# A change to a kernel

A Trainium2 kernel in raw Bass. Each change is traced through the code before it is run; then its result is given, and at the end why.

## The inputs

From the reference program:

~~~python
D_MODEL = 1024
BATCH = 1
SEQ = 1024
DEPTH = 2
DEC_BATCH = 1
DEC_SEQ = 32
PAST_LEN = 256
CHUNK = 64
N_EVEN = (DEPTH + 1) // 2
N_ODD = DEPTH // 2
EPS = 1e-6
A_CHUNK = 128
A_GROUPS = 4
A_WIDTH = D_MODEL
A_GROUP_DIM = A_WIDTH // A_GROUPS
B_HEAD_DIM = 64
B_WIDTH = D_MODEL
B_HEADS = B_WIDTH // B_HEAD_DIM
B_GROUPS = 2
B_STATE = 128
B_CONV = 4
B_CONV_DIM = B_WIDTH + 2 * B_GROUPS * B_STATE
SSD_BLOCK = 128
C_HEADS = 8
C_HEAD_DIM = D_MODEL // C_HEADS
C_WIDTH = C_HEADS * C_HEAD_DIM
Q_BLOCK = 128
EVEN_IN = 3 * A_WIDTH + B_WIDTH + B_CONV_DIM + B_HEADS
EVEN_SPLITS = (A_WIDTH, 2 * A_WIDTH, 3 * A_WIDTH, 3 * A_WIDTH + B_WIDTH, 3 * A_WIDTH + B_WIDTH + B_CONV_DIM)
ODD_IN = 4 * C_WIDTH + C_HEADS
ODD_SPLITS = (C_WIDTH, 2 * C_WIDTH, 3 * C_WIDTH, 4 * C_WIDTH)
kernel_name = "hybrid_stream_gmlp_ssd_fox_step"
~~~

The reference program's inputs, by name, type and shape:

~~~text
x_prompt: float32 [1, 1024, 1024]
x_sample: float32 [1, 32, 1024]
cache_fox_k: float32 [1, 1, 256, 8, 128]
cache_fox_v: float32 [1, 1, 256, 8, 128]
cache_fox_logf: float32 [1, 1, 256, 8]
state_ssd: float32 [1, 1, 16, 64, 128]
state_conv: float32 [1, 1, 3, 1536]
norm_pre: float32 [2, 1024]
norm_post: float32 [2, 1024]
w_in_even: float32 [1, 1024, 5648]
w_out_even: float32 [1, 2048, 1024]
gmlp_ws: float32 [1, 4, 128, 128]
gmlp_bs: float32 [1, 4, 128]
gmlp_gv: float32 [1, 4, 256]
ssd_conv_w: float32 [1, 1536, 4]
ssd_conv_b: float32 [1, 1536]
ssd_dt_bias: float32 [1, 16]
ssd_a_log: float32 [1, 16]
ssd_d: float32 [1, 16]
ssd_norm_g: float32 [1, 1024]
w_in_odd: float32 [1, 1024, 4104]
fox_b_forget: float32 [1, 8]
w_out_odd: float32 [1, 1024, 1024]
fox_gq: float32 [1, 128]
fox_gk: float32 [1, 128]
~~~

## The kernel

This version passes the check below. Parts that the changes do not touch are left out, as marked.

~~~python
import concourse.bass as bass
from concourse import mybir
from contextlib import ExitStack, contextmanager
f32 = mybir.dt.float32
f32r = mybir.dt.float32r
ALU = mybir.AluOpType
ACT = mybir.ActivationFunctionType
AX = mybir.AxisListType
P = 128
D = 1024
KT = D // P
SEQ, DEC = 1024, 32
TOK = SEQ + DEC
NB = SEQ // P
CH = TOK // 3
PAST = 256
EPS = 1e-6
EVEN_IN, XBC0, DT0 = 5648, 4096, 5632
XBC_TILES = 12
HEADS_B, GROUPS_B, HP = 16, 2, 64
# ... lines 21 to 24 left out
PADW = 3 + SEQ + 3 + DEC
CONVW = PADW - 3
SAMP = 3 + SEQ + 3
KEYS = SEQ + PAST + DEC
NEG = -30000.0
NEGBIG = -1e30
W_BC, W_DT, W_XZ, W_V, W_UZ, W_OE, W_F, W_QKVZ, W_OO, W_END = 0, 4, 5, 21, 29, 45, 61, 62, 94, 102
PRE0, POST0, PRE1, POST1, GSSD, CONVB, GQ, GK, CTX = 0, 8, 16, 24, 32, 40, 52, 53, 54
N_ROWS = CTX + 36
QUADS = [(0, 4, P), (4, 4, P), (8, 1, DEC)]
def tile_no(first, per, t):
    return first, per, t
def times(w, k, add):
    first, per, t = w
    return first * k + add + per * k * t
def loads_of_slot(w):
    first, per, t = w
    if per == 1:
        assert isinstance(t, int)
        first, t = first + t, 0
    return 16 * (first // 2 + 1) + 16 * (per // 2) * t
def slot(w):
    first, per, t = w
    return (first + (t if per == 1 else 0)) % 2
class Order:
# ... lines 50 to 55 left out
    def fence(self):
        self.eng.wait_ge(self.sem, self.base + self.n)
    @contextmanager
    def loop(self, start, end, per):
        before = self.base + self.n
        with self.eng.Fori(start, end) as t:
            self.base, self.n = before - per * start + per * t, 0
            yield t
            assert self.n == per, f"the loop's body counts {self.n}, not {per}"
        self.base, self.n = before + per * (end - start), 0
def hybrid_trunk(nc, x_prompt, x_sample, cache_k, cache_v, cache_logf, state_ssd, state_conv,
# ... lines 67 to 74 left out
    def S(name):
        if name not in sems:
            sems[name] = ctx.enter_context(nc.semaphore(name))
        return sems[name]
    base = (nc.sbuf_base + 63) // 64 * 64
    end = nc.sbuf_usable_end
    BIG = KT * TOK * 4
    A_H, A_R3 = 0, 2 * BIG
    A_R4 = A_R3 + 8 * 9 * P * 4
    A_R5 = A_R4 + BIG
    A_W = A_R5 + BIG
# ... lines 86 to 92 left out
    class Region:
        def __init__(self, offset, limit):
            self.at, self.limit = offset, limit
        def __call__(self, name, shape, dt=f32):
            t = at(name, self.at, shape, dt)
            size = 4
            for s in shape[1:]:
                size *= s
            self.at += (size + 31) // 32 * 32
            assert self.at <= self.limit, (name, self.at - self.limit)
            return t
    HH = at("HH", A_H, [P, KT, TOK], f32r)
    HL = at("HL", A_H + BIG, [P, KT, TOK], f32r)
# ... lines 106 to 110 left out
    IDENT = const("IDENT", [P, P])
    ONES = const("ONES", [P, P])
    COLS = const("COLS", [P, N_ROWS])
    CONVW_SB = const("CONVW", [P, XBC_TILES, TAPS])
    DCOL = const("DCOL", [P, 8])
    small = const("small", [P, 64])
    SS, MS, RT, RR = small[:, 0:9], small[:, 9:18], small[:, 18:27], small[:, 27:36]
    DTB, AL, EAL, BF = small[:, 36:37], small[:, 37:38], small[:, 38:39], small[:, 39:40]
# ... lines 119 to 127 left out
    CT = r("CT", [P, 2, TOK])
    BTOK = r("BTOK", [P, 2, 9, P])
    CBT = r("CBT", [P, 2, 9, P])
    m_at = r.at
    M = r("M", [P, 2, 9, P])
    BT = at("BT", m_at, [P, 2, TOK])
    ACSROW = r("ACSROW", [HEADS_B, TOK])
    XR = r("XR", [P, PADW])
    ACC = r("ACC", [P, CONVW])
    rows_at = r.at
# ... lines 138 to 143 stand in the diff
    r = Region(c_phase, end - base)
    MASKT = r("MASKT", [P, P])
    CST = r("CST", [P, 6, XBC_TILES])
    SEL = r("SEL", [HEADS_B, 2, P])
    DECB = r("DECB", [P, HEADS_B, 9])
    DECR = r("DECR", [HEADS_B, HEADS_B, 9])
    TOKQ = r("TOKQ", [P, 4, 9, HEADS_B])
# ... lines 151 to 161 stand in the diff
    YA = at("YA", A_R3, [P, 8, 9 * P])
    r = Region(A_R4, A_R5)
    VG = r("VG", [P, TOK])
    GVB = r("GVB", [P, A_GROUPS, 2 * P])
    vs_at = r.at
    SQV = r("SQV", [P, 9, 2 * P])
# ... lines 168 to 209 left out
    PB = [ctx.enter_context(nc.psum_tensor(f"PB{i}", [P, 512], f32)) for i in range(8)]
# ... lines 211 to 219 left out
    def norm_chunk(n):
        c = n % 3
        if n < 3:
            return [(slice(0, CH), QT[:, c * CH:(c + 1) * CH])]
        if c < 2:
            return [(slice(0, CH), KALL[:, c * CH:(c + 1) * CH])]
        return [(slice(0, SEQ - 2 * CH), KALL[:, 2 * CH:SEQ]), (slice(SEQ - 2 * CH, CH), KALL[:, SEQ + PAST:KEYS])]
# ... lines 227 to 232 stand in the diff
        def load_w(w, src, cols=P):
            if not isinstance(w[2], int) or w[0] + w[1] * w[2] >= 2:
                sp.wait_ge(S("w_low"), times(w, 1, -1))
            sp.dma_start(WRAW[:, slot(w), :, 0:cols], src).then_inc(S(f"w_raw{slot(w)}"), 16)
        def even(col, n=P):
            return w_even[:, :, bass.ds(col, n)]
        for i, (src, rows) in enumerate([
# ... lines 240 to 247 left out
            sp.dma_start(ROWS[rows[0]:rows[0] + rows[1], :], src).then_inc(S("rows_in"), 16)
# ... lines 249 to 254 left out
        sp.dma_start(CONVW_SB[:, :, :], conv_w[0].rearrange("(t p) k -> p t k", p=P)).then_inc(S("par_in"), 16)
        sp.dma_start(DTB[0:HEADS_B, :], dt_bias[0].unsqueeze(1)).then_inc(S("par_in"), 16)
        sp.dma_start(AL[0:HEADS_B, :], a_log[0].unsqueeze(1)).then_inc(S("par_in"), 16)
        sp.dma_start(BF[0:HEADS_C, :], b_forget[0].unsqueeze(1)).then_inc(S("par_in"), 16)
        for j in range(1, 4):
            load_w(tile_no(W_BC, 1, j), even(XBC0 + (8 + j) * P))
        load_w(tile_no(W_DT, 1, 0), even(DT0, HEADS_B), HEADS_B)
        def states_out(t):
            sp.wait_ge(S("fs_out"), t + 1)
            for j, dst in enumerate((ssd_prompt, ssd_sample)):
                sp.dma_start(dst[0, 0].rearrange("(t h) p n -> t (h p) n", h=2)[t], FSO[:, j, :]) \
                    .then_inc(S("ssd_stored"), 16)
        def pair_loads(t):
            load_w(tile_no(W_XZ, 2, t), even(XBC0 + P * t))
            load_w(tile_no(W_XZ + 1, 2, t), even(3 * D + P * t))
            if not isinstance(t, int) or t > 0:
                sp.wait_ge(S("si_used"), t)
            sp.dma_start(SI[:, :], state_ssd[0, 0].rearrange("(t h) p n -> t (h p) n", h=2)[t]) \
                .then_inc(S("si_in"), 16)
        pair_loads(0)
        with sp.Fori(1, 8) as t:
            pair_loads(t)
            states_out(t - 1)
        load_w(tile_no(W_V, 1, 0), even(D))
        load_w(tile_no(W_V, 1, 1), even(D + P))
        states_out(7)
        sp.wait_ge(S("cso"), 1)
        for j, dst in enumerate((conv_prompt, conv_sample)):
            for q in range(3):
                sp.dma_start(dst[0, 0, q].rearrange("(t p) -> t p", p=P),
                             CSO[(3 * j + q) * XBC_TILES:(3 * j + q + 1) * XBC_TILES, :]).then_inc(S("conv_stored"), 16)
        sp.wait_ge(S("yb"), 8)
        sp.wait_ge(S("y_turn"), 24)
        sp.dma_start(GVB[:, :, :].rearrange("p g k -> p (g k)"),
                     gmlp_gv[0:1].rearrange("a g k -> a (g k)").broadcast_to([P, D])).then_inc(S("gv_in"), 16)
# ... lines 290 to 359 left out
        turn_moves(6, last=True)
        turn_moves(7, project=False)
# ... lines 362 to 372 left out
    def _(pool):
        order = Order(pool, S("pool_order"))
        def split_low(w):
            pool.wait_ge(S("w_high"), times(w, 1, 1))
            if not isinstance(w[2], int) or w[0] + w[1] * w[2] >= 2:
                pool.wait_ge(S("p_chunk"), times(w, 3, -3))
            pool.tensor_tensor(WL[:, slot(w), :, :], WRAW[:, slot(w), :, :], WH[:, slot(w), :, :].bitcast(f32),
                               ALU.subtract).then_inc(S("w_low"), 1)
        def split_lows(ws):
            for w in ws:
                split_low(w)
        order(pool.memset(IDENT[:, :], 0.0))
        order.fence()
        order(pool.affine_select(out=IDENT[:, :], in_=IDENT[:, :], compare_op=ALU.not_equal, fill=1.0, base=0,
                                 pattern=[[-1, P]], channel_multiplier=1))
        order(pool.memset(MASKT[:, :], 0.0))
# ... lines 389 to 399 stand in the diff
        with pool.Fori(0, 8) as n:
            split_lows([tile_no(W_OE + j, 2, n) for j in range(2)])
        split_low(tile_no(W_F, 1, 0))
        pool.wait_ge(S("h1_lo"), 8)
        order(pool.memset(MASKD[:, :], 0.0))
        order.fence()
# ... lines 406 to 409 left out
        def turn_parts(p):
            def squares(n):
                pool.wait_ge(S(f"c_read{n % 3}"), times(tile_no(W_QKVZ - 8 + (Q_ if n < 3 else K_), 4, p), 1, 1))
                if n == 0:
                    wait(pool, "n_done", 2 * p)
# ... lines 415 to 439 left out
    def _(pe):
        def mm(out, lhsT, rhs, start=True, stop=True):
            return pe.matmul(out, lhsT, rhs, start=start, stop=stop)
        def turn(out, in_):
            n = in_.shape[0]
            return pe.transpose(out, in_, IDENT[0:n, 0:n])
# ... lines 446 to 448 left out
        def project_chunk(w, u, c, hi, lo, start=True, stop=True, ready=None, ks=range(KT)):
            if c == 0:
                pe.wait_ge(S("w_low"), times(w, 1, 1))
            if start and not (isinstance(u[2], int) and u[0] + u[1] * u[2] == 0):
                pe.wait_ge(S(f"c_read{c}"), times(u, 1, 0))
            cols = slice(c * CH, (c + 1) * CH)
            for k in ks:
                if ready:
                    pe.wait_ge(S(ready), k + 1)
                wh, wl = WH[:, slot(w), k, :], WL[:, slot(w), k, :]
                mm(PB[c][:, 0:CH], wh, hi[:, k, cols], start=start and k == 0, stop=False)
                mm(PB[c][:, 0:CH], wh, lo[:, k, cols], start=False, stop=False)
                last = mm(PB[c][:, 0:CH], wl, hi[:, k, cols], start=False, stop=stop and k == KT - 1)
            if ks[-1] == KT - 1:
                last.then_inc(S("p_chunk"), 1)
        def project(w, u, hi, lo, start=True, stop=True, ready=None):
            for c in range(3):
                project_chunk(w, u, c, hi, lo, start, stop, ready if c == 0 else None)
# ... lines 467 to 470 left out
        turn(PB[3][:, P:P + 8], DEXP[:, :, :].rearrange("t j p -> t (j p)")).then_inc(S("rows_turn"), 1)
        pe.wait_ge(S("cols"), 1)
        for q, (b0, nb, rows) in enumerate(QUADS):
            pe.wait_ge(S("xn"), b0 + nb)
            for k in range(KT):
                i = q * KT + k
                if i >= 4:
                    pe.wait_ge(S("h_lo"), i - 3)
                for j in range(nb):
# ... lines 480 to 486 stand in the diff
        for g in range(GROUPS_B):
            for b0, nb, rows in QUADS:
                for what in range(2):
                    if n >= 3:
                        pe.wait_ge(S("cb_read"), n - 2)
                    bank = PB[5 + n % 3]
                    for j in range(nb):
                        cols = slice((b0 + j) * P, (b0 + j) * P + rows)
# ... lines 495 to 499 left out
                    n += 1
        pe.wait_ge(S("dt_rows"), 1)
        for i, row in enumerate((RW[0], RW[2], RW[3], ACSROW)):
            for b in range(NB + 1):
                out = PB[3] if i < 3 else PB[4]
                o = (i * 9 if i < 3 else 0) + b
# ... lines 506 to 577 stand in the diff
            vt = [tile_no(W_V + j, 2, i) for j in range(2)]
            project(vt[0], vt[0], HH, HL)
            project(vt[1], vt[1], HH, HL)
            pe.wait_ge(S("v_tok"), 6 * i)
            pe.wait_ge(S("cso"), 1)
            for j, src in enumerate((VG, UG)):
                pe.wait_ge(S("c_read2"), times(vt[j], 1, 1))
# ... lines 585 to 593 left out
        for n in range(6):
# ... lines 595 to 598 left out
            mm(PB[(3, 4, 5, 6, 7, 3)[n]][:, 0:CH], ONES[:, :], RSY[:, g, c * CH:(c + 1) * CH]).then_inc(S("gs_mm"), 1)
# ... lines 600 to 653 left out
        for b in range(NB + 1):
            cols = slice(SEQ + PAST, KEYS) if b == NB else span(b)
# ... lines 656 to 667 left out
        def nf_rows(h, c, bank):
            cols = slice(c * 512, min(KEYS, c * 512 + 512))
# ... lines 670 to 781 left out
        turn_steps(7, project=False)
# ... lines 783 to 792 left out
        for k in range(8):
            pe.wait_ge(S("x2"), k + 1)
            for q, (b0, nb, rows) in enumerate(QUADS):
                if k >= 2:
                    pe.wait_ge(S("y_tok"), 3 * (k - 2) + q + 1)
                bank, off = ((3, 4, 5), (6, 7, 0))[k % 2][q], 0
# ... lines 799 to 803 left out
    def _(act):
        def copy(out, in_, scale=1.0):
            return act.activation(out, in_, ACT.Copy, scale=scale)
        order = Order(act, S("act_order"))
        def split_high(w):
            act.wait_ge(S(f"w_raw{slot(w)}"), loads_of_slot(w))
            if not isinstance(w[2], int) or w[0] + w[1] * w[2] >= 2:
                act.wait_ge(S("p_chunk"), times(w, 3, -3))
            copy(WH[:, slot(w), :, :], WRAW[:, slot(w), :, :]).then_inc(S("w_high"), 1)
        def read_chunks(w, outs, func=ACT.Copy, rows=P):
            for c in range(3):
                act.wait_ge(S("p_chunk"), times(w, 3, c + 1))
                for i, (cols, out) in enumerate(outs[c]):
                    last = act.activation(out, PB[c][0:rows, cols], func)
                last.then_inc(S(f"c_read{c}"), 1)
        def whole(t, rows=P):
            return [[(slice(0, CH), t[0:rows, c * CH:(c + 1) * CH])] for c in range(3)]
        def parted(t, prompt0, sample0):
            two = SEQ - 2 * CH
            return [[(slice(0, CH), t[:, prompt0:prompt0 + CH])],
                    [(slice(0, CH), t[:, prompt0 + CH:prompt0 + 2 * CH])],
                    [(slice(0, two), t[:, prompt0 + 2 * CH:prompt0 + SEQ]),
                     (slice(two, CH), t[:, sample0:sample0 + DEC])]]
# ... lines 827 to 846 left out
        for q, (b0, nb, rows) in enumerate(QUADS):
            for k in range(KT):
                i = q * KT + k
                act.wait_ge(S("x_t"), i + 1)
                act.activation(HH[:, k, b0 * P:b0 * P + nb * rows], PB[3 + i % 4][:, 0:nb * rows], ACT.Copy,
                               scale=COLS[:, PRE0 + k:PRE0 + k + 1]).then_inc(S("h_hi"), 1)
        def conv_silu(n, out):
            act.wait_ge(S("conv"), n + 1)
            order(act.activation(out[:, 0:SEQ], ACC[:, 0:SEQ], ACT.Silu))
            act.activation(out[:, SEQ:TOK], ACC[:, SEQ + 3:CONVW], ACT.Silu).then_inc(S("conv_act"), 1)
        for j in range(4):
            w = tile_no(W_BC, 1, j)
            if j > 0:
                act.wait_ge(S("conv"), j)
            read_chunks(w, parted(XR, 3, SAMP))
            split_high(tile_no(W_BC, 1, j + 2))
            conv_silu(j, (BT, CT)[j // 2][:, j % 2, :])
# ... lines 864 to 869 stand in the diff
                for what in range(2):
                    act.wait_ge(S("cb_mm"), n + 1)
                    width = rows if what == 0 else P
                    dst = (CBT, BTOK)[what][0:rows, g, b0:b0 + nb, 0:width]
# ... lines 874 to 890 stand in the diff
        order(copy(TOKQ[:, 0:3, 0:NB, :], b3[:, :, 0:NB, :]))
        order(copy(TOKQ[0:DEC, 0:3, NB, :], b3[0:DEC, :, NB, :]))
# ... lines 893 to 928 stand in the diff
        act.wait_ge(S("y_turn"), 24)
        def roots(src, name, at_count, done):
            act.wait_ge(S(name), at_count)
            act.activation(src, src, ACT.Sqrt).then_inc(S(done), 1)
        def inverse_root(x, done):
            order(act.activation(x, x, ACT.Ln))
            order.fence()
            act.activation(x, x, ACT.Exp, scale=-0.5).then_inc(S(done), 1)
# ... lines 937 to 951 left out
        for k in range(8):
            act.wait_ge(S("yb_x"), k + 1)
            copy(HH[:, k, :], HX[:, k, :]).then_inc(S("hi"), 1)
        act.wait_ge(S("ya"), 8)
        for k in range(8):
            copy(YAH[:, k, :], YA[:, k, 0:TOK]).then_inc(S("ya_hi"), 1)
        with order.loop(0, 8, 0) as n:
            w0, w1 = tile_no(W_OE, 2, n), tile_no(W_OE + 1, 2, n)
# ... lines 960 to 974 left out
        read_chunks(tile_no(W_F, 1, 0), whole(FW[0], HEADS_C), rows=HEADS_C)
        split_high(tile_no(W_F + 2, 1, 0))
        log1p_exp_steps(HEADS_C, FW[2][:, :], FW[3][:, :], FW[4][:, :], FW[5][:, :], "fc", 1)
        def turn_steps(t, attend=True, project=True):
            p = t + 1
            two = SEQ - 2 * CH
            def read(i):
# ... lines 982 to 984 left out
                cols = slice(c * CH, (c + 1) * CH)
# ... lines 986 to 999 left out
                    act.wait_ge(S("c_read2"), times(tile_no(W_QKVZ - 8 + Z_, 4, p), 1, 1))
# ... lines 1001 to 1010 left out
            def probs_read(b):
                blocks = b + 1 if b < NB else 3
                for g in range(0, blocks, 4):
# ... lines 1014 to 1020 left out
                    else:
                        src = bank[:, 0:3 * P].rearrange("p (b l) -> p b l", l=P)
# ... lines 1023 to 1025 left out
            for i in range(STEPS):
# ... lines 1027 to 1060 left out
                if attend and i <= NB:
                    act.wait_ge(S("sm"), 9 * t + i + 1)
                    rows = sample_rows(i)
                    width = PAST + DEC if i == NB else (i + 1) * P
# ... lines 1065 to 1074 left out
        turn_steps(7, project=False)
# ... lines 1076 to 1091 left out
        for k in range(8):
            for q, (b0, nb, rows) in enumerate(QUADS):
                bank, off = ((3, 4, 5), (6, 7, 0))[k % 2][q], 0
# ... lines 1095 to 1100 left out
    def _(dve):
        order = Order(dve, S("dve_order"))
        def tt(out, a, b, op):
            return dve.tensor_tensor(out, a, b, op)
        def ts(out, a, s1, s2, op0, op1=ALU.bypass):
            return dve.tensor_scalar(out, a, s1, s2, op0, op1) if s2 is not None else \
                dve.tensor_scalar(out, a, s1, None, op0)
        def stt(out, a, s, b, op0, op1):
            return dve.scalar_tensor_tensor(out=out, in0=a, scalar=s, in1=b, op0=op0, op1=op1)
# ... lines 1110 to 1125 left out
        for q, (b0, nb, rows) in enumerate(QUADS):
            for k in range(KT):
                i = q * KT + k
                cols = slice(b0 * P, b0 * P + nb * rows)
# ... lines 1130 to 1132 left out
        def conv(n, tile, w):
            dve.wait_ge(S("c_read2"), times(w, 1, 1))
            if not isinstance(n, int) or n > 0:
                dve.wait_ge(S("conv_act"), n)
            past = COLS[:, CTX:CTX + 36].rearrange("p (r t) -> p r t", t=XBC_TILES)
            order(dve.tensor_copy(XR[:, 3 + SEQ:SAMP], past[:, :, tile]))
            order(dve.tensor_copy(CST[:, 0:3, tile], XR[:, SEQ:SEQ + 3]))
            order(dve.tensor_copy(CST[:, 3:6, tile], XR[:, SAMP + DEC - 3:SAMP + DEC]))
            order.fence()
            taps = CONVW_SB[:, tile, :]
            order(ts(ACC[:, :], XR[:, 0:CONVW], taps[:, 0:1], COLS[:, CONVB:CONVB + XBC_TILES][:, bass.ds(tile, 1)],
                     ALU.mult, ALU.add))
            for k in range(1, TAPS):
                order.fence()
                ins = stt(ACC[:, :], XR[:, k:k + CONVW], taps[:, k:k + 1], ACC[:, :], ALU.mult, ALU.add)
                if k < TAPS - 1:
                    order(ins)
            ins.then_inc(S("conv"), 1)
        dve.wait_ge(S("par_in"), 64)
        dve.wait_ge(S("p_chunk"), 1)
# ... lines 1153 to 1155 left out
        def log1p_exp(raw, bias, x, neg, e, w1, lg, c, name, first):
            order(ts(x, raw, bias, None, ALU.add))
            order.fence()
            order(ts(neg, x, -1.0, None, ALU.mult))
            order.fence()
            tt(neg, x, neg, ALU.min).then_inc(S(name), 1)
            dve.wait_ge(S(name + "_a"), 1)
# ... lines 1163 to 1175 stand in the diff
        log1p_exp(RW[4][:, :], DTB[0:HEADS_B, :], RW[0][:, :], RW[5][:, :], RW[6][:, :], RW[1][:, :], RW[2][:, :],
                  RW[7][:, :], "dtc", 1)
        order(stt(RW[0][:, :], RW[0][:, :], 0.0, RW[2][:, :], ALU.max, ALU.add))
        order.fence()
        dve.wait_ge(S("dtc_a"), 3)
        order(ts(RW[6][:, :], RW[0][:, :], EAL[0:HEADS_B, :], -1.0, ALU.mult, ALU.mult))
# ... lines 1182 to 1190 left out
        tt(RW[5][:, SEQ:TOK], ACSROW[:, TOK - 1:TOK].broadcast_to([HEADS_B, DEC]), ACSROW[:, SEQ:TOK], ALU.subtract) \
            .then_inc(S("dtc"), 1)
        dve.wait_ge(S("dtc_a"), 4)
        order(tt(RW[2][:, :], RW[5][:, :], RW[0][:, :], ALU.mult))
        one = IDENT[0:HEADS_B, 0:HEADS_B].unsqueeze(2)
        order(tt(DECR[:, :, 0:NB], one.broadcast_to([HEADS_B, HEADS_B, NB]),
                 RW[3][:, P - 1:SEQ:P].unsqueeze(1).broadcast_to([HEADS_B, HEADS_B, NB]), ALU.mult))
        tt(DECR[:, :, NB:NB + 1], one,
# ... lines 1199 to 1284 stand in the diff
        dve.wait_ge(S("yb"), 8)
        order(dve.memset(V[:, :, NB * P:], 0.0))
        order(dve.memset(RSY[:, :, :], 0.0))
        order.fence()
        dve.wait_ge(S("gv_in"), 48)
        for g in range(GROUPS_B):
            with order.loop(2 * g, 2 * g + 2, 9) as i:
# ... lines 1292 to 1304 left out
                ts(GSM[:, 2, 0:9], GSM[:, 0, 0:9], 1.0 / (2 * P), EPS, ALU.mult, ALU.add).then_inc(S("v_ms"), 1)
                for j in range(2):
                    yb = YB[:, 2 * i + j, :]
                    order(tt(TMP[:, :], yb, yb, ALU.mult))
                    order.fence()
                    tt(RSY[:, g, :], RSY[:, g, :], TMP[:, :], ALU.add).then_inc(S("y_sq"), 1)
# ... lines 1311 to 1371 left out
            dve.wait_ge(S("c_read2"), times(tile_no(W_OE, 1, n), 1, 1))
# ... lines 1373 to 1499 left out
        turn_steps(7, project=False)
# ... lines 1501 to 1504 left out
            dve.wait_ge(S("c_read2"), times(tile_no(W_OO - 8, 1, n), 1, 1))
# ... lines 1506 to 1538 left out
~~~

## The check

Each version is built for the chip and then run in the instruction-level simulator with its race detector on. The run must end, and the outputs must be finite and agree with the reference within bounds. A version can fail by a data race, a semaphore race, a deadlock, NaN or inf, wrong values, a read of memory that it has not written, or a refusal by the build. The simulator fills memory that was never written with NaN and refuses most reads of bytes that still belong to an earlier tile. The race detector takes semaphore waits and drains, with what follows from them, as order. Queue order serves between TensorE's matmuls and transposes, except in the row-tile case below; on another engine it does not order a compute instruction's write after an earlier compute instruction's read, whatever the distance. It also counts as data races, when nothing orders them, two engines on one PSUM bank and 32-partition quadrant, reads included; two matmuls from different row tiles of one tiling mode into one bank and quadrant; and two Pool instructions in which different Q7 cores both read or both write the same 16 partitions, the cores being counted from each operand's start partition. A wait on an engine's compute instruction covers its earlier compute instructions. Most reads of SBUF or PSUM bytes last written under another tensor's name are refused, padding included.

## Change 1, to the kernel above

~~~diff
--- before.py
+++ after.py
@@ -138,6 +138,7 @@
     XC = r("XC", [P, TOK])
     XD = r("XD", [P, 9, P])
     XW = r("XW", [P, 9, P])
+    YF = XD[:, :, :].rearrange("p b d -> p (b d)")[:, 0:TOK]
     YT = XW
     ST = r("ST", [P, 9, P])
     rows_end = r.at
@@ -151,11 +152,10 @@
     FS = r("FS", [P, 2, P])
     FSO = r("FSO", [P, 2, P])
     SI = r("SI", [P, P])
-    ZS = r("ZS", [P, TOK])
     CSO = r("CSO", [6 * XBC_TILES, P])
     r = Region(rows_at, rows_end)
     RW = [r(f"DTROW{i}", [HEADS_B, TOK]) for i in range(4)]
-    r = Region(A_R5, A_W)
+    r = Region(A_R5 + 4 * TOK * 4, A_W)
     RW += [r(f"DTROW{i}", [HEADS_B, TOK]) for i in range(4, 8)]
     YB = at("YB", A_R5, [P, 8, TOK])
     V = at("V", A_R3, [P, 8, 9 * P])
@@ -227,6 +227,9 @@
     def wait(eng, name, value):
         if not isinstance(value, int) or value > 0:
             eng.wait_ge(S(name), value)
+    PAIR_STEPS = 6
+    DECAYS = ((0, 0), (0, 1), (1, 0), (1, 1), (0, 2), (1, 2))
+    DECAYS_OF_STEP = ((0, 1), (2, 3), (4, 5))
     block = ctx.enter_context(nc.Block())
     @block.sync
     def _(sp):
@@ -389,11 +392,25 @@
         order.fence()
         pool.affine_select(out=MASKT[:, :], in_=MASKT[:, :], compare_op=ALU.is_ge, fill=NEG, base=0,
                            pattern=[[1, P]], channel_multiplier=-1).then_inc(S("masks"), 1)
-        for w in range(W_XZ):
+        for w in range(W_XZ + 2):
             split_low(tile_no(w, 1, 0))
-        with pool.Fori(0, 8) as t:
-            split_lows([tile_no(W_XZ + j, 2, t) for j in range(2)])
-        with pool.Fori(0, 4) as i:
+        def pair_parts(t, g):
+            u = t - 1
+            for n, (j, q) in enumerate(DECAYS):
+                b0, nb, rows = QUADS[q]
+                pool.wait_ge(S("mexp"), 6 * u + n + 1)
+                m = M[0:rows, j, b0:b0 + nb, 0:rows]
+                pool.tensor_tensor(m, m, CBT[0:rows, g, b0:b0 + nb, 0:rows], ALU.mult).then_inc(S("m"), 1)
+            split_low(tile_no(W_XZ + 2, 2, t))
+            pool.wait_ge(S("yf"), 3 * u + 3)
+            pool.wait_ge(S("c_read2"), times(tile_no(W_XZ + 1, 2, u), 1, 1))
+            pool.tensor_tensor(YB[:, u, :], YB[:, u, :], YF, ALU.mult).then_inc(S("yb"), 1)
+            split_low(tile_no(W_XZ + 3, 2, t))
+        with pool.Fori(1, 5) as t:
+            pair_parts(t, 0)
+        with pool.Fori(5, 9) as t:
+            pair_parts(t, 1)
+        with pool.Fori(1, 4) as i:
             split_lows([tile_no(W_V + j, 2, i) for j in range(2)])
         with pool.Fori(0, 8) as t:
             split_lows([tile_no(W_UZ + j, 2, t) for j in range(2)])
@@ -480,7 +497,7 @@
                     last = turn(PB[3 + i % 4][:, j * P:j * P + rows], XS[0:rows, b0 + j, k * P:(k + 1) * P])
                 last.then_inc(S("x_t"), 1)
         pe.wait_ge(S("h_lo"), 24)
-        for w in range(W_XZ):
+        for w in range(W_XZ + 2):
             project(tile_no(w, 1, 0), tile_no(w, 1, 0), HH, HL)
         pe.wait_ge(S("conv_act"), 4)
         n = 0
@@ -506,72 +523,69 @@
                 turn(out[0:sample_rows(b), o * HEADS_B:(o + 1) * HEADS_B], row[:, span(b)])
         mm(PB[4][:, 256:256 + 9 * HEADS_B], ONES[0:HEADS_B, :], DECR[:, :, :].rearrange("k h b -> k (h b)")) \
             .then_inc(S("dt_turn"), 1)
-        def pair_front(g, t):
-            pe.wait_ge(S("conv_act"), 5 + t)
-            if isinstance(t, int) and t == 0:
-                pe.wait_ge(S("tokq"), 1)
-                pe.wait_ge(S("cb_read"), 12)
-            else:
-                pe.wait_ge(S("yf"), 3 * t)
-            for q, (b0, nb, rows) in enumerate(QUADS):
-                for j in range(nb):
-                    last = turn(PB[3 + q][0:rows, j * P:(j + 1) * P], XC[:, (b0 + j) * P:(b0 + j) * P + rows])
-                last.then_inc(S("xc_turn"), 1)
-            pe.wait_ge(S("sel"), t + 1)
-            def decay_rows(n):
-                j, q = ((0, 0), (0, 1), (1, 0), (1, 1), (0, 2), (1, 2))[n]
-                if n >= 2:
-                    pe.wait_ge(S("seg"), 6 * t + n - 1)
-                b0, nb, rows = QUADS[q]
-                width = nb * rows
-                mm(PB[6 + n % 2][:, 0:width], SEL[:, j, :], ACSROW[:, b0 * P:b0 * P + width]).then_inc(S("bc"), 1)
-            decay_rows(0)
-            decay_rows(1)
-            for q, (b0, nb, rows) in enumerate(QUADS):
-                pe.wait_ge(S("xw"), 3 * t + q + 1)
-                if q == 2:
-                    pe.wait_ge(S("si_in"), 16 * t + 16)
-                    turn(PB[5][:, P:2 * P], SI[:, :]).then_inc(S("si_used"), 1)
-                for j in range(nb):
-                    last = mm(PB[3 + q][:, j * P:(j + 1) * P], BTOK[0:rows, g, b0 + j, :], XW[0:rows, b0 + j, :])
-                last.then_inc(S("ds"), 1)
-            for n in range(2, 6):
-                decay_rows(n)
-            pe.wait_ge(S("st"), t + 1)
-            turn(PB[5][:, 2 * P:3 * P], FS[:, 0, :])
-            turn(PB[5][:, 3 * P:4 * P], FS[:, 1, :]).then_inc(S("fs_turn"), 1)
-        def pair_back(g, t):
-            pe.wait_ge(S("m"), 6 * t + 6)
-            pe.wait_ge(S("fs_out"), t + 1)
-            for q, (b0, nb, rows) in enumerate(QUADS):
-                intra, state = PB[(3, 5, 7)[q]], PB[(4, 6, 7)[q]]
-                off = P if q == 2 else 0
-                for j in range(nb):
-                    b = b0 + j
-                    for i in range(2):
-                        mm(intra[0:rows, j * P + i * HP:j * P + (i + 1) * HP], M[0:rows, i, b, 0:rows],
-                           XD[0:rows, b, i * HP:(i + 1) * HP])
-                    last = mm(state[0:rows, off + j * P:off + (j + 1) * P], CT[:, g, b * P:b * P + rows], ST[:, b, :])
-                last.then_inc(S("y_mm"), 1)
-            for q, (b0, nb, rows) in enumerate(QUADS):
-                if q < 2:
-                    pe.wait_ge(S("yt"), 3 * t + (1 if q == 0 else 3))
-                for j in range(nb):
-                    last = turn(PB[3 + q][:, j * P:j * P + rows], YT[0:rows, b0 + j, :])
-                last.then_inc(S("y_turn"), 1)
-        for g in range(GROUPS_B):
-            t0 = 4 * g
-            xz = [tile_no(W_XZ + j, 2, t0) for j in range(2)]
-            project(xz[0], xz[0], HH, HL)
-            project(xz[1], xz[1], HH, HL)
-            pair_front(g, t0)
-            with pe.Fori(t0 + 1, t0 + 4) as t:
-                xz = [tile_no(W_XZ + j, 2, t) for j in range(2)]
-                project(xz[0], xz[0], HH, HL)
-                pair_back(g, t - 1)
-                project(xz[1], xz[1], HH, HL)
-                pair_front(g, t)
-            pair_back(g, t0 + 3)
+        def pair_steps(t, g, project=True):
+            u = t - 1
+            for i in range(PAIR_STEPS):
+                if project:
+                    w = tile_no(W_XZ + i // 3, 2, t)
+                    project_chunk(w, w, i % 3, HH, HL)
+                if i == 0:
+                    pe.wait_ge(S("conv_act"), 5 + u)
+                    wait(pe, "yf", 3 * u)
+                    for q, (b0, nb, rows) in enumerate(QUADS):
+                        for j in range(nb):
+                            last = turn(PB[3 + q][0:rows, j * P:(j + 1) * P], XC[:, (b0 + j) * P:(b0 + j) * P + rows])
+                        last.then_inc(S("xc_turn"), 1)
+                    pe.wait_ge(S("sel"), u + 1)
+                if i == 1:
+                    for q, (b0, nb, rows) in enumerate(QUADS):
+                        pe.wait_ge(S("xw"), 3 * u + q + 1)
+                        if q == 2:
+                            pe.wait_ge(S("si_in"), 16 * u + 16)
+                            turn(PB[5][:, P:2 * P], SI[:, :]).then_inc(S("si_used"), 1)
+                        for j in range(nb):
+                            last = mm(PB[3 + q][:, j * P:(j + 1) * P], BTOK[0:rows, g, b0 + j, :], XW[0:rows, b0 + j, :])
+                        last.then_inc(S("ds"), 1)
+                for n in DECAYS_OF_STEP[i] if i < 3 else ():
+                    j, q = DECAYS[n]
+                    if n >= 2:
+                        pe.wait_ge(S("seg"), 6 * u + n - 1)
+                    b0, nb, rows = QUADS[q]
+                    width = nb * rows
+                    mm(PB[6 + n % 2][:, 0:width], SEL[:, j, :], ACSROW[:, b0 * P:b0 * P + width]).then_inc(S("bc"), 1)
+                if i == 3:
+                    pe.wait_ge(S("st"), u + 1)
+                    turn(PB[5][:, 2 * P:3 * P], FS[:, 0, :])
+                    turn(PB[5][:, 3 * P:4 * P], FS[:, 1, :]).then_inc(S("fs_turn"), 1)
+                for q in {3: (0,), 4: (1, 2)}.get(i, ()):
+                    b0, nb, rows = QUADS[q]
+                    pe.wait_ge(S("m"), 6 * u + (3, 4, 6)[q])
+                    if q == 1:
+                        pe.wait_ge(S("seg"), 6 * u + 6)
+                    if q == 2:
+                        pe.wait_ge(S("fs_out"), u + 1)
+                    intra, state = PB[(3, 6, 5)[q]], PB[(4, 7, 5)[q]]
+                    off = P if q == 2 else 0
+                    for j in range(nb):
+                        b = b0 + j
+                        for k in range(2):
+                            mm(intra[0:rows, j * P + k * HP:j * P + (k + 1) * HP], M[0:rows, k, b, 0:rows],
+                               XD[0:rows, b, k * HP:(k + 1) * HP])
+                        last = mm(state[0:rows, off + j * P:off + (j + 1) * P], CT[:, g, b * P:b * P + rows], ST[:, b, :])
+                    last.then_inc(S("y_mm"), 1)
+                if i == 5:
+                    for q, (b0, nb, rows) in enumerate(QUADS):
+                        pe.wait_ge(S("yt"), 3 * u + q + 1)
+                        for j in range(nb):
+                            last = turn(PB[3 + q][:, j * P:j * P + rows], YT[0:rows, b0 + j, :])
+                        last.then_inc(S("y_turn"), 1)
+        pe.wait_ge(S("tokq"), 1)
+        pe.wait_ge(S("cb_read"), 12)
+        with pe.Fori(1, 5) as t:
+            pair_steps(t, 0)
+        with pe.Fori(5, 8) as t:
+            pair_steps(t, 1)
+        pair_steps(8, 1, project=False)
         pe.wait_ge(S("yf"), 24)
         turn(PB[3][0:6 * XBC_TILES, 0:P], CST[:, :, :].rearrange("p r t -> p (r t)")).then_inc(S("cst_turn"), 1)
         with pe.Fori(0, 4) as i:
@@ -864,6 +878,24 @@
         w = tile_no(W_DT, 1, 0)
         read_chunks(w, whole(RW[4], HEADS_B), rows=HEADS_B)
         split_high(tile_no(W_DT + 2, 1, 0))
+        act.wait_ge(S("conv"), 4)
+        read_chunks(tile_no(W_XZ, 2, 0), parted(XR, 3, SAMP))
+        split_high(tile_no(W_XZ + 2, 2, 0))
+        def log1p_exp_steps(rows, neg, e, w1, lg, name, first):
+            act.wait_ge(S(name), first)
+            act.activation(e, neg, ACT.Exp).then_inc(S(name + "_a"), 1)
+            act.wait_ge(S(name), first + 1)
+            order(act.activation(lg, w1, ACT.Ln))
+            order.fence()
+            act.activation(neg, lg, ACT.Exp, scale=-1.0).then_inc(S(name + "_a"), 1)
+        log1p_exp_steps(HEADS_B, RW[5][:, :], RW[6][:, :], RW[1][:, :], RW[2][:, :], "dtc", 1)
+        act.wait_ge(S("par_in"), 64)
+        act.activation(EAL[0:HEADS_B, :], AL[0:HEADS_B, :], ACT.Exp).then_inc(S("dtc_a"), 1)
+        act.wait_ge(S("dtc"), 3)
+        order(act.activation(RW[5][:, :], RW[5][:, :], ACT.Exp))
+        act.activation(RW[3][:, :], ACSROW[:, :], ACT.Exp).then_inc(S("dtc_a"), 1)
+        read_chunks(tile_no(W_XZ + 1, 2, 0), whole(YB[:, 0, :]), ACT.Silu)
+        split_high(tile_no(W_XZ + 3, 2, 0))
         n = 0
         for g in range(GROUPS_B):
             for b0, nb, rows in QUADS:
@@ -874,17 +906,6 @@
                     src = PB[5 + n % 3][0:rows, 0:nb * P].rearrange("p (b c) -> p b c", c=P)[:, :, 0:width]
                     copy(dst, src).then_inc(S("cb_read"), 1)
                     n += 1
-        def log1p_exp_steps(rows, neg, e, w1, lg, name, first):
-            act.wait_ge(S(name), first)
-            act.activation(e, neg, ACT.Exp).then_inc(S(name + "_a"), 1)
-            act.wait_ge(S(name), first + 1)
-            act.activation(lg, w1, ACT.Ln).then_inc(S(name + "_a"), 1)
-        log1p_exp_steps(HEADS_B, RW[5][:, :], RW[6][:, :], RW[1][:, :], RW[2][:, :], "dtc", 1)
-        act.wait_ge(S("par_in"), 64)
-        act.activation(EAL[0:HEADS_B, :], AL[0:HEADS_B, :], ACT.Exp).then_inc(S("dtc_a"), 1)
-        act.wait_ge(S("dtc"), 3)
-        order(act.activation(RW[5][:, :], RW[5][:, :], ACT.Exp))
-        act.activation(RW[3][:, :], ACSROW[:, :], ACT.Exp).then_inc(S("dtc_a"), 1)
         act.wait_ge(S("dt_turn"), 1)
         b3 = PB[3][:, 0:3 * 9 * HEADS_B].rearrange("p (q b h) -> p q b h", q=3, h=HEADS_B)
         b4 = PB[4][:, 0:9 * HEADS_B].rearrange("p (b h) -> p b h", h=HEADS_B)
@@ -893,36 +914,41 @@
         order(copy(TOKQ[:, 3, 0:NB, :], b4[:, 0:NB, :]))
         order(copy(TOKQ[0:DEC, 3, NB, :], b4[0:DEC, NB, :]))
         copy(DECB[:, :, :].rearrange("p h b -> p (h b)"), PB[4][:, 256:256 + 9 * HEADS_B]).then_inc(S("tokq"), 1)
-        def read_x(t):
-            act.wait_ge(S("conv"), 4 + t)
-            read_chunks(tile_no(W_XZ, 2, t), parted(XR, 3, SAMP))
-            split_high(tile_no(W_XZ + 2, 2, t))
-        def read_gate(t):
-            if isinstance(t, int) and t == 0:
-                act.wait_ge(S("dt_rows"), 1)
-                act.wait_ge(S("dt_turn"), 1)
-            else:
-                act.wait_ge(S("yb"), t)
-            conv_silu(4 + t, XC)
-            read_chunks(tile_no(W_XZ + 1, 2, t), whole(ZS), ACT.Silu)
-            split_high(tile_no(W_XZ + 3, 2, t))
-        def front(t):
-            for n, (j, q) in enumerate(((0, 0), (0, 1), (1, 0), (1, 1), (0, 2), (1, 2))):
-                b0, nb, rows = QUADS[q]
-                act.wait_ge(S("seg"), 6 * t + n + 1)
-                m = M[0:rows, j, b0:b0 + nb, 0:rows]
-                act.activation(m, m, ACT.Exp).then_inc(S("mexp"), 1)
-            act.wait_ge(S("fs_turn"), t + 1)
-            if not isinstance(t, int) or t > 0:
-                act.wait_ge(S("ssd_stored"), 32 * t)
-            copy(FSO[:, :, :].rearrange("p j n -> p (j n)"), PB[5][:, 2 * P:4 * P]).then_inc(S("fs_out"), 1)
-        read_x(0)
-        read_gate(0)
-        front(0)
+        def pair_steps(t, project=True):
+            u = t - 1
+            for i in range(PAIR_STEPS):
+                c = i % 3
+                w = tile_no(W_XZ + i // 3, 2, t)
+                if project:
+                    if i == 0:
+                        act.wait_ge(S("conv"), 4 + t)
+                    act.wait_ge(S("p_chunk"), times(w, 3, c + 1))
+                    if i < 3:
+                        for cols, out in parted(XR, 3, SAMP)[c]:
+                            last = copy(out, PB[c][:, cols])
+                    else:
+                        last = act.activation(YB[:, t, c * CH:(c + 1) * CH], PB[c][:, 0:CH], ACT.Silu)
+                    last.then_inc(S(f"c_read{c}"), 1)
+                    if c == 2:
+                        split_high(tile_no(W_XZ + 2 + i // 3, 2, t))
+                for n in DECAYS_OF_STEP[i] if i < 3 else ():
+                    j, q = DECAYS[n]
+                    b0, nb, rows = QUADS[q]
+                    act.wait_ge(S("seg"), 6 * u + n + 1)
+                    m = M[0:rows, j, b0:b0 + nb, 0:rows]
+                    act.activation(m, m, ACT.Exp).then_inc(S("mexp"), 1)
+                if i == 3:
+                    act.wait_ge(S("fs_turn"), u + 1)
+                    wait(act, "ssd_stored", 32 * u)
+                    copy(FSO[:, :, :].rearrange("p j n -> p (j n)"), PB[5][:, 2 * P:4 * P]).then_inc(S("fs_out"), 1)
+                if project and i == 5:
+                    act.wait_ge(S("yf"), 3 * t)
+                    conv_silu(4 + t, XC)
+        act.wait_ge(S("dt_rows"), 1)
+        conv_silu(4, XC)
         with order.loop(1, 8, 1) as t:
-            read_x(t)
-            read_gate(t)
-            front(t)
+            pair_steps(t)
+        pair_steps(8, project=False)
         act.wait_ge(S("cst_turn"), 1)
         copy(CSO[:, :], PB[3][0:6 * XBC_TILES, 0:P]).then_inc(S("cso"), 1)
         act.wait_ge(S("yb"), 8)
@@ -1163,13 +1189,12 @@
             ts(w1, e, 1.0, None, ALU.add).then_inc(S(name), 1)
             dve.wait_ge(S(name), 2)
             order(ts(c, w1, -1.0, None, ALU.add))
-            order(dve.reciprocal(neg, w1))
             order.fence()
             order(tt(c, e, c, ALU.subtract))
             order.fence()
+            dve.wait_ge(S(name + "_a"), 2)
             order(tt(c, c, neg, ALU.mult))
             order.fence()
-            dve.wait_ge(S(name + "_a"), 2)
             order(tt(lg, lg, c, ALU.add))
             order.fence()
         dve.wait_ge(S("c_read2"), W_DT + 1)
@@ -1199,86 +1224,78 @@
            RW[3][:, TOK - 1:TOK].unsqueeze(1).broadcast_to([HEADS_B, HEADS_B, 1]), ALU.mult).then_inc(S("dt_rows"), 1)
         def heads_of(q, t, b0, nb, rows):
             return TOKQ[0:rows, q, b0:b0 + nb, bass.ds(2 * t, 2)].unsqueeze(3).broadcast_to([rows, nb, 2, HP])
-        def front(g, t):
-            if not isinstance(t, int) or t > 0:
-                dve.wait_ge(S("bc"), 6 * t)
-            if isinstance(t, int) and t == 0:
-                dve.wait_ge(S("tokq"), 1)
-            order(ts(SEL[:, 0, :], ONES[0:HEADS_B, :], IDENT[0:HEADS_B, bass.ds(2 * t, 1)], None, ALU.mult))
-            ts(SEL[:, 1, :], ONES[0:HEADS_B, :], IDENT[0:HEADS_B, bass.ds(2 * t + 1, 1)], None, ALU.mult) \
-                .then_inc(S("sel"), 1)
-            for q, (b0, nb, rows) in enumerate(QUADS):
-                dve.wait_ge(S("xc_turn"), 3 * t + q + 1)
-                src = PB[3 + q][0:rows, 0:nb * P].rearrange("p (b j d) -> p b j d", j=2, d=HP)
-                for i, dst in enumerate((XD, XW)):
-                    last = tt(dst[0:rows, b0:b0 + nb, :].rearrange("p b (j d) -> p b j d", j=2), src,
-                              heads_of(i, t, b0, nb, rows), ALU.mult)
-                last.then_inc(S("xw"), 1)
-            def decays(n):
-                j, q = ((0, 0), (0, 1), (1, 0), (1, 1), (0, 2), (1, 2))[n]
-                b0, nb, rows = QUADS[q]
-                dve.wait_ge(S("bc"), 6 * t + n + 1)
-                for i in range(nb):
-                    last = stt(M[0:rows, j, b0 + i, 0:rows], PB[6 + n % 2][0:rows, i * P:i * P + rows],
-                               TOKQ[0:rows, 3, b0 + i, bass.ds(2 * t + j, 1)], MASKT[0:rows, 0:rows],
-                               ALU.subtract, ALU.min)
-                last.then_inc(S("seg"), 1)
-            decays(0)
-            decays(1)
-            dve.wait_ge(S("ds"), 3 * t + 3)
-            if not isinstance(t, int) or t > 0:
-                dve.wait_ge(S("fs_turn"), t)
-            order(dve.memset(ST[:, 0, :], 0.0))
-            order(dve.tensor_copy(ST[:, 1, :], PB[3][:, 0:P]))
-            dve.wait_ge(S("si_used"), t + 1)
-            order(dve.tensor_copy(ST[:, NB, :], PB[5][:, P:2 * P]))
-            for b in range(1, NB + 1):
-                order.fence()
-                dst = ST[:, b + 1, :] if b < NB - 1 else FS[:, b - NB + 1, :]
-                new = PB[3 + b // 4][:, (b % 4) * P:(b % 4 + 1) * P]
-                for i in range(2):
-                    cols = slice(i * HP, (i + 1) * HP)
-                    ins = stt(dst[:, cols], ST[:, b, cols], DECB[:, bass.ds(2 * t + i, 1), b:b + 1].rearrange("p a b -> p (a b)"),
-                              new[:, cols], ALU.mult, ALU.add)
-                    if b < NB or i == 0:
-                        order(ins)
-            ins.then_inc(S("st"), 1)
-            for n in range(2, 6):
-                decays(n)
-            for n, (j, q) in enumerate(((0, 0), (0, 1), (1, 0), (1, 1), (0, 2), (1, 2))):
-                b0, nb, rows = QUADS[q]
-                dve.wait_ge(S("mexp"), 6 * t + n + 1)
-                m = M[0:rows, j, b0:b0 + nb, 0:rows]
-                tt(m, m, CBT[0:rows, g, b0:b0 + nb, 0:rows], ALU.mult).then_inc(S("m"), 1)
-        def back(t):
-            for q, (b0, nb, rows) in enumerate(QUADS):
-                intra, state = PB[(3, 5, 7)[q]], PB[(4, 6, 7)[q]]
-                off = P if q == 2 else 0
-                dve.wait_ge(S("y_mm"), 3 * t + q + 1)
-                yt = YT[0:rows, b0:b0 + nb, :]
-                order(tt(yt.rearrange("p b (j d) -> p b j d", j=2),
-                         state[0:rows, off:off + nb * P].rearrange("p (b j d) -> p b j d", j=2, d=HP),
-                         heads_of(2, t, b0, nb, rows), ALU.mult))
-                order.fence()
-                tt(yt, yt, intra[0:rows, 0:nb * P].rearrange("p (b d) -> p b d", d=P), ALU.add).then_inc(S("yt"), 1)
-            for q, (b0, nb, rows) in enumerate(QUADS):
-                cols = slice(b0 * P, b0 * P + nb * rows)
-                dve.wait_ge(S("y_turn"), 3 * t + q + 1)
-                stt(YB[:, t, cols], XC[:, cols], DCOL[:, bass.ds(t, 1)], PB[3 + q][:, 0:nb * rows], ALU.mult, ALU.add) \
-                    .then_inc(S("yf"), 1)
-            dve.wait_ge(S("yf"), 3 * t + 3)
-            dve.wait_ge(S("c_read2"), times(tile_no(W_XZ + 1, 2, t), 1, 1))
-            tt(YB[:, t, :], YB[:, t, :], ZS[:, :], ALU.mult).then_inc(S("yb"), 1)
-        PAIR = 28
-        for g in range(GROUPS_B):
-            t0 = 4 * g
-            conv(4 + t0, t0, tile_no(W_XZ, 2, t0))
-            front(g, t0)
-            with order.loop(t0 + 1, t0 + 4, PAIR) as t:
-                back(t - 1)
-                conv(4 + t, t, tile_no(W_XZ, 2, t))
-                front(g, t)
-            back(t0 + 3)
+        def decays(u, n):
+            j, q = DECAYS[n]
+            b0, nb, rows = QUADS[q]
+            dve.wait_ge(S("bc"), 6 * u + n + 1)
+            for i in range(nb):
+                last = stt(M[0:rows, j, b0 + i, 0:rows], PB[6 + n % 2][0:rows, i * P:i * P + rows],
+                           TOKQ[0:rows, 3, b0 + i, bass.ds(2 * u + j, 1)], MASKT[0:rows, 0:rows],
+                           ALU.subtract, ALU.min)
+            last.then_inc(S("seg"), 1)
+        def pair_steps(t, project=True):
+            u = t - 1
+            for i in range(PAIR_STEPS):
+                if i == 0:
+                    wait(dve, "bc", 6 * u)
+                    order(ts(SEL[:, 0, :], ONES[0:HEADS_B, :], IDENT[0:HEADS_B, bass.ds(2 * u, 1)], None, ALU.mult))
+                    ts(SEL[:, 1, :], ONES[0:HEADS_B, :], IDENT[0:HEADS_B, bass.ds(2 * u + 1, 1)], None, ALU.mult) \
+                        .then_inc(S("sel"), 1)
+                    wait(dve, "yb", u)
+                    for q, (b0, nb, rows) in enumerate(QUADS):
+                        dve.wait_ge(S("xc_turn"), 3 * u + q + 1)
+                        src = PB[3 + q][0:rows, 0:nb * P].rearrange("p (b j d) -> p b j d", j=2, d=HP)
+                        for k, dst in enumerate((XD, XW)):
+                            last = tt(dst[0:rows, b0:b0 + nb, :].rearrange("p b (j d) -> p b j d", j=2), src,
+                                      heads_of(k, u, b0, nb, rows), ALU.mult)
+                        last.then_inc(S("xw"), 1)
+                for n in DECAYS_OF_STEP[i] if i < 2 else ():
+                    decays(u, n)
+                if i == 1:
+                    dve.wait_ge(S("ds"), 3 * u + 3)
+                    wait(dve, "fs_turn", u)
+                    order(dve.memset(ST[:, 0, :], 0.0))
+                    order(dve.tensor_copy(ST[:, 1, :], PB[3][:, 0:P]))
+                    dve.wait_ge(S("si_used"), u + 1)
+                    order(dve.tensor_copy(ST[:, NB, :], PB[5][:, P:2 * P]))
+                    for b in range(1, NB + 1):
+                        order.fence()
+                        dst = ST[:, b + 1, :] if b < NB - 1 else FS[:, b - NB + 1, :]
+                        new = PB[3 + b // 4][:, (b % 4) * P:(b % 4 + 1) * P]
+                        for k in range(2):
+                            cols = slice(k * HP, (k + 1) * HP)
+                            decay = DECB[:, bass.ds(2 * u + k, 1), b:b + 1].rearrange("p a b -> p (a b)")
+                            ins = stt(dst[:, cols], ST[:, b, cols], decay, new[:, cols], ALU.mult, ALU.add)
+                            if b < NB or k == 0:
+                                order(ins)
+                    ins.then_inc(S("st"), 1)
+                    decays(u, 4)
+                    decays(u, 5)
+                if project and i == 3:
+                    conv(4 + t, t, tile_no(W_XZ, 2, t))
+                if i == 4:
+                    for q, (b0, nb, rows) in enumerate(QUADS):
+                        intra, state = PB[(3, 6, 5)[q]], PB[(4, 7, 5)[q]]
+                        off = P if q == 2 else 0
+                        dve.wait_ge(S("y_mm"), 3 * u + q + 1)
+                        yt = YT[0:rows, b0:b0 + nb, :]
+                        order(tt(yt.rearrange("p b (j d) -> p b j d", j=2),
+                                 state[0:rows, off:off + nb * P].rearrange("p (b j d) -> p b j d", j=2, d=HP),
+                                 heads_of(2, u, b0, nb, rows), ALU.mult))
+                        order.fence()
+                        tt(yt, yt, intra[0:rows, 0:nb * P].rearrange("p (b d) -> p b d", d=P), ALU.add) \
+                            .then_inc(S("yt"), 1)
+                if i == 5:
+                    for q, (b0, nb, rows) in enumerate(QUADS):
+                        cols = slice(b0 * P, b0 * P + nb * rows)
+                        dve.wait_ge(S("y_turn"), 3 * u + q + 1)
+                        stt(YF[:, cols], XC[:, cols], DCOL[:, bass.ds(u, 1)], PB[3 + q][:, 0:nb * rows],
+                            ALU.mult, ALU.add).then_inc(S("yf"), 1)
+        conv(4, 0, tile_no(W_XZ, 2, 0))
+        dve.wait_ge(S("tokq"), 1)
+        with order.loop(1, 8, 28) as t:
+            pair_steps(t)
+        pair_steps(8, project=False)
         dve.wait_ge(S("cso"), 1)
         dve.wait_ge(S("ssd_stored"), 256)
         dve.wait_ge(S("conv_stored"), 96)
~~~

### Trace

1. The hunks in order.
 - Allocation: `YF` becomes a view of `XD`, `ZS` goes, and DTROW4 to DTROW7 move to `A_R5 + 4*TOK*4`.
 - Constants: `PAIR_STEPS`, `DECAYS`, `DECAYS_OF_STEP`.
 - Pool: it splits W_XZ and W_XZ+1 early, then takes the M·CBT products (`m`) and the gate product (`yb`).
 - PE: it projects the first pair early, and `pair_steps` replaces front and back (banks 0-2 projections, 3-7 work).
 - ACT: pair 0 is read before the CBT copies, `log1p_exp_steps` gains an Exp of -ln, and `pair_steps` writes silu(z) into `YB[:, t]`.
 - DVE: the reciprocal goes, and `pair_steps` writes `YF`.

2. Space and aliasing. `YB` is [P, 8, TOK] at A_R5, and TOK·4 = 4224 bytes is a multiple of 32. DTROW4..7 therefore lie on YB rows 4..7 of partitions 0-15, ending exactly at A_W = A_R5 + 8·4224. The limit holds. Early silu writes YB row 0 (t=0), which no longer overlaps any DTROW. Row 4 is written at t=4, far after the last RW[4..7] use: `tokq` and `dt_rows` precede pair 1. RW[4..7] are written and read under their own names, and YB row 4 is wholly written by ACT (three chunks of 352 = 1056) before Pool reads it under YB.

3. `YF = XD[...]` flattened, 9·128 = 1152 columns, cut to 1056. It is the same tensor name. DVE writes all 1056 columns (512+512+32) before Pool reads them. Does a write of YF race PE's reads of XD in the intra matmuls? DVE waits `y_turn` ≥ 3u+1 for the first quad, and its columns 0:512 are XD blocks 0-3. PE had issued every y_mm matmul before those turns, and `y_turn` completes after them, matmuls completing in program order. Closed. Next trip DVE writes XD after `wait(dve, "yb", u)`; for pair u that is the product of pairs 0..u-1, so Pool's YF read has ended. XW/YT: DVE writes XW after `yb` u, which follows `yf` 3u, hence `y_turn` 3u, so PE has read YT. Closed.

4. `SEL` is rewritten after `bc` 6u. Closed. `sel` count u+1 meets PE's wait.

5. PE banks in one trip (u).
 - i=0: turns of XC go to PB3-5 after `yf` 3u (DVE has read the y turns) and `conv_act` 5+u. PB3-5 before the first trip: `tokq` ≥ 1 covers ACT's reads of PB3/PB4, and `cb_read` ≥ 12 covers PB5-7.
 - Decays 0,1 go to PB6, PB7. Earlier readers of PB6/PB7 are the intra and state products of quad 1 in the previous pair, read by DVE before `yt` 3u; PE waits `yt` before its y turns. Closed.
 - i=1: the state matmuls go to PB3-5 after `xw` for each q. Decays 2,3 go to PB6/PB7 after `seg` 6u+1, 6u+2.
 - i=2: decays 4,5 after `seg` 6u+3, 6u+4.
 - i=3: FS turns in PB5 [256:512] after `st`, then quad 0 intra/state into PB3/PB4 after `m` 6u+3. DVE's reads of PB3/PB4 ended at `st`, which PE has waited for.
 - i=4: quad 1 into PB6/PB7 after `seg` 6u+6, and quad 2 into PB5 after `fs_out` u+1. Closed.
 - i=5: turns into PB3, PB4, PB5 after `yt` q+1. Does bank 4 still have a reader? Quad 0's state in PB4 was read before `yt` 3u+1. PB5 was read by quad 2 before 3u+3. Closed.

6. Does DVE's read of PB3 at i=0, q=0 collide with PE? PE turns q=1 into PB4 meanwhile, a different bank. At i=1 PE writes PB5 (SI turn, q=2) after `xw` 3u+3, DVE's last PB5 read. DVE's quad 0 work at i=4 reads PB3/PB4 while PE writes PB6/7 and PB5. ACT's FSO copy reads PB5 at `fs_turn`, and PE's next PB5 write waits `fs_out`. Closed. When DVE reads `ST[:, NB]` from PB5, it has `ds` 3u+3.

7. `m` threshold against DECAYS order (0,0),(0,1),(1,0),(1,1),(0,2),(1,2): quad 0 needs n=0,2, thus 3; quad 1 needs n=1,3, thus 4; quad 2 needs 5, thus 6. Right. DVE `decays` rewrites M for pair u: M was last read by PE at pair u-1 (y_mm, covered by DVE's `y_turn` wait) and by Pool (`m`, which PE waited for). BT overlays M: BT is read by PE's CBT/BTOK work; `cb_mm` precedes `tokq`, which DVE waits for. ACT's conv_silu writes of BT precede that too. Closed.

8. DVE order of decays: i=0: 0,1; i=1: 2,3, then states, then 4,5. Does `st` come before decays 4,5 with PE's `bc` 5,6 at i=2? PE i=2 needs `seg` 6u+3, 6u+4, done in i=1 before the state. ACT exps 4,5 at its i=2 wait `seg` 5,6. PE i=1 decays follow `ds`; DVE's decays 2,3 wait `bc` 3,4 and precede the `ds` wait. No cycle. PE's i=0 XC turn waits `conv_act` 5+u, made at the end of ACT's previous trip after `yf` 3t, with conv 4+t by DVE at i=3. PE's projection of pair t, c0..c2, lies in steps 0-2 of trip t; ACT reads in steps 0-2; DVE conv at i=3 waits `c_read2` for W_XZ tile. Good.

9. ACT's i=0 waits `conv` 4+t: at t=1, conv count 5 = conv(4), the end of XR's previous use. Good. ACC: DVE conv(4+t) waits `conv_act` 4+t, made by the previous trip's conv_silu. XC is rewritten by conv_silu after `yf` 3t = 3u+3, so DVE's XC reads ended, and PE's earlier.

10. Weights: load slots. Pool's `split_low(tile W_XZ+2, 2, t)` at t=1 is tile 5+2+2 = 9; tiles 0-6 are split in the `range(W_XZ+2)` loop. Tile 7 is W_XZ+2 at t=0, whose reader is PE's project in trip t=1. W_XZ = 5, so the early loop covers 0..6. Pool's trip 1 splits W_XZ+2+2·1 = 9 and W_XZ+3+2 = 10. Are tiles 7 and 8 split anywhere? `range(W_XZ + 2)` yields 0..6 only.

11. Check `tile_no(first, per, t)`: number = first + per·t. Constants "W_BC, W_DT, W_XZ, W_V" are 0, 4, 5, 21. Pool calls pair_parts for t = 1..8, tiles 9,10 to 23,24; afterwards `Fori(1, 4)` takes W_V+2.., tiles 23 onwards: i=1 gives 23, 24. That would split 23 and 24 twice. In pair_parts `u = t - 1`, but `split_low` is passed `t`: `tile_no(W_XZ + 2, 2, t)` = 7 + 2t. At t=1 it is 9. ACT's counterpart at trip t=1, `split_high(tile_no(W_XZ + 2 + i // 3, 2, t))`, gives 9 and 10, and ACT's early calls `tile_no(W_XZ + 2, 2, 0)` and `(W_XZ + 3, 2, 0)` give 7 and 8. So ACT splits 7, 8 high and Pool never splits them low.

12. Is that exact? Pool's increments of `w_low`: 7 from tiles 0..6, then two per trip. PE in trip t=1, i=0, waits `w_low` ≥ times((5,2,1),1,1) = 5+1+2 = 8. Pool's eighth increment is `split_low(tile 9)`, after `mexp` 1..6 in pair_parts(1), and it waits `w_high` ≥ 10 and `p_chunk` ≥ 27-3 = 24.

13. Is the eighth increment reachable? PE has projected tiles 0..6, `p_chunk` = 21. PE stops at `project_chunk` c=0 of trip 1 before any XC turn, with `w_low` = 7 < 8. Pool waits `mexp` ≥ 1, which needs `seg` from DVE, which needs `bc` from PE's i=0 decays, which come after the blocked projection. ACT waits `p_chunk` ≥ times((5,2,1),3,1) = 22, also blocked; DVE waits `xc_turn` 1. All four wait in a circle.

14. Left-out lines could only matter if Pool split 7 and 8 elsewhere. The printed Pool text runs from the `masks` memset through the pair loops without a gap at this point, and the loads' `w_low` wait (tile 9 needs `w_low` ≥ 8) blocks SP as well.

15. Other places, briefly. The -ln exponential as 1/w1 leaves `dtc_a` counts at 2, 3, 4 as before. Pool's YB product reads SBUF only, and the M product likewise. These do not alter the order of events.

16. The PE wait for `w_low` ≥ 8 and Pool's wait for `mexp` ≥ 1 are certain on every schedule, before any output of a pair is formed. The forecast is a deadlock in the first trip of the pair loops.

Verdict before the run: it deadlocks (chance of passing: 4 in 100).

### Result

The version deadlocked.

~~~text
DeadlockException: Deadlock detected!
simulate(): machine quiescent with 7 timeline(s) still parked — deadlock:
  Core 0: PL waits for ACT, ACT waits for PE, PE waits for PL.
  The program has branches, so an instruction said to be still to come may never run.
  Core 0: PL is stuck at I-573 (TensorTensor, kernel.py:403): mexp (Sem143) is 0 and must be >= 1. ACT I-5217 (Activation, kernel.py:939) would add 1, but comes 3 instructions after I-5209, where ACT is stuck; 11 more instructions would add to it.
  Core 0: ACT is stuck at I-5209 (Activation, kernel.py:820): p_chunk (Sem125) is 21 and must be >= 22. PE I-1659 (Matmult, kernel.py:459) would add 1, but comes 24 instructions after I-1634, where PE is stuck; 80 more instructions would add to it.
  Core 0: PE is stuck at I-1634 (RegisterAlu, just before kernel.py:459): w_low (Sem113) is 7 and must be >= 8. PL I-604 (TensorTensor, kernel.py:382) would add 1, but comes 13 instructions after I-573, where PL is stuck; 22 more instructions would add to it.
  Core 0: DVE is stuck at I-6386 (RegisterAlu, just before kernel.py:1130): xc_turn (Sem164) is 0 and must be >= 1. PE I-1671 (Matmult, kernel.py:462) would add 1, but comes 30 instructions after I-1634, where PE is stuck; 8 more instructions would add to it.
  Core 0: SP is stuck at I-8128 (FusedRegOps, just before kernel.py:275): si_used (Sem115) is 0 and must be >= 1. PE I-1727 (Matmult, kernel.py:462) would add 1, but comes 74 instructions after I-1634, where PE is stuck; 2 more instructions would add to it.
~~~

## Trying a fix

Steps 11 to 13 found this: PE's `w_low` 7 of 8 lacks tile 7, and Pool's `mexp` 0 of 1 precedes its next split. The same lookahead slip makes ACT's `split_high` of tile 9 precede `fs_out` 1, which SP's `states_out(0)` needs before it loads tile 9.

~~~diff
--- before.py
+++ after.py
@@ -397,4 +397,5 @@
         def pair_parts(t, g):
             u = t - 1
+            split_low(tile_no(W_XZ, 2, t))
             for n, (j, q) in enumerate(DECAYS):
                 b0, nb, rows = QUADS[q]
@@ -402,9 +403,8 @@
                 m = M[0:rows, j, b0:b0 + nb, 0:rows]
                 pool.tensor_tensor(m, m, CBT[0:rows, g, b0:b0 + nb, 0:rows], ALU.mult).then_inc(S("m"), 1)
-            split_low(tile_no(W_XZ + 2, 2, t))
+            split_low(tile_no(W_XZ + 1, 2, t))
             pool.wait_ge(S("yf"), 3 * u + 3)
             pool.wait_ge(S("c_read2"), times(tile_no(W_XZ + 1, 2, u), 1, 1))
             pool.tensor_tensor(YB[:, u, :], YB[:, u, :], YF, ALU.mult).then_inc(S("yb"), 1)
-            split_low(tile_no(W_XZ + 3, 2, t))
         with pool.Fori(1, 5) as t:
             pair_parts(t, 0)
@@ -930,6 +930,6 @@
                         last = act.activation(YB[:, t, c * CH:(c + 1) * CH], PB[c][:, 0:CH], ACT.Silu)
                     last.then_inc(S(f"c_read{c}"), 1)
-                    if c == 2:
-                        split_high(tile_no(W_XZ + 2 + i // 3, 2, t))
+                    if i == 5:
+                        split_high(tile_no(W_XZ + 3, 2, t))
                 for n in DECAYS_OF_STEP[i] if i < 3 else ():
                     j, q = DECAYS[n]
@@ -942,4 +942,6 @@
                     wait(act, "ssd_stored", 32 * u)
                     copy(FSO[:, :, :].rearrange("p j n -> p (j n)"), PB[5][:, 2 * P:4 * P]).then_inc(S("fs_out"), 1)
+                    if project:
+                        split_high(tile_no(W_XZ + 2, 2, t))
                 if project and i == 5:
                     act.wait_ge(S("yf"), 3 * t)
~~~

Pool now splits tile 5+2t before its `mexp` waits and tile 6+2t after them: tiles 7 to 22 once each, 23 left to `Fori(1, 4)`. ACT's split of 7+2t follows `fs_out` t, so SP can pass `states_out(t - 1)` and load it. The high splits keep their order. Other waits recount without a cycle; what remains is a data race or an alias in left-out lines that the deadlock hid. Chance of passing: 80 in 100.

The patched version passed the check.

The run confirms that the patched order has no cycle and no race that the check sees; it was not run on a chip. The patch cures the fault and keeps the merged steps. It gives up lookahead: for t = 1 to 7 Pool splits tiles 5+2t and 6+2t only in the trip that projects them, and ACT's split of tile 7+2t moves behind the `FSO` copy. No run had the Pool hunk without ACT's, so the second cycle rests on the code. Loading tiles in SP before `states_out` is another place to mend the second cycle.

## Why change 1 failed

The rule is the code's own wait counts: a count that a queue waits for has to be reachable by increments that do not lie behind that wait. Before the change Pool's split loop had no `mexp` wait, so it could not be held by PE's later work. For the second cycle the same rule runs through SP: the old kernel was protected because `front(0)` preceded `read_x(1)`. A chip would hang too: the Trainium skill's page on hangs names unsatisfiable semaphore waits as a cause.

The trace in hindsight. The forecast was right; steps 10 to 13 decided it.
Step 13, "All four wait in a circle": the message's cycle has three, PL, ACT and PE; DVE is parked behind PE at `xc_turn`.
Step 14, "(tile 9 needs `w_low` ≥ 8) blocks SP as well": 8 is that wait's value, but SP is stuck earlier, at `si_used` 1.
SP's order against ACT's i = 2 split was never traced, so the second cycle was missed. Step 11's double split of 23 and 24 is gone in the patched version, where Pool's trip 8 ends with tile 22.

To carry over. When a split or load loop is moved one trip ahead and merged with work that waits on other engines, list which tile each trip handles on every queue, and check that no increment a consumer waits for lies behind a new wait of the producer that itself needs work behind the consumer's wait, through any queue. An increment behind a new wait is safe where that wait can be met without the consumer going on.
